# A change to a kernel

A Trainium2 kernel in Tile. Each change is traced through the code before it is run; then its result is given, and at the end why.

## The inputs

From the reference program:

~~~python
D_MODEL = 2048
BATCH = 1
SEQ = 512
DEPTH = 1
DEC_BATCH = 8
DEC_SEQ = 1
PAST_LEN = 4096
PAGE_SIZE = 128
MIX_WIDTH = D_MODEL
DN_WIDTH = MIX_WIDTH // 2
DN_HEADS = 8
DN_HEAD_DIM = DN_WIDTH // DN_HEADS
CONV_W = 4
CHUNK = 64
POOL_WIDTH = MIX_WIDTH - DN_WIDTH
POOL_WINDOWS = (2, 4, 8, 16)
N_POOL_GROUPS = len(POOL_WINDOWS)
POOL_GROUP = POOL_WIDTH // N_POOL_GROUPS
POOL_BUF = max(POOL_WINDOWS) - 1
D_FF = -(-8 * D_MODEL // (3 * 256)) * 256
IN_COLS = 4 * DN_WIDTH + 2 * DN_HEADS + POOL_WIDTH
EPS = 1e-6
kernel_name = "hymba_gdn_pool_decoder_step"
_drawn_inputs = setup_inputs
def setup_inputs(seed: int = 0) -> dict:
    key = jax.random.key(seed)
    ks = jax.random.split(key, 20)
    f32 = jnp.float32
    def nrm(k, shape, scale):
        return jax.random.normal(k, shape, f32) * scale
    x_prompt = nrm(ks[0], (BATCH, SEQ, D_MODEL), 1.0)
    x_sample = nrm(ks[1], (DEC_BATCH, DEC_SEQ, D_MODEL), 1.0)
    state_delta = nrm(ks[2], (DEPTH, DEC_BATCH, DN_HEADS, DN_HEAD_DIM, DN_HEAD_DIM), DN_HEAD_DIM ** -0.5)
    state_conv = nrm(ks[3], (DEPTH, DEC_BATCH, CONV_W - 1, 3 * DN_WIDTH), 1.0)
    state_pool = nrm(ks[4], (DEPTH, DEC_BATCH, POOL_BUF, POOL_WIDTH), 1.0)
    norm_mix = 1.0 + nrm(ks[5], (DEPTH, D_MODEL), 0.02)
    w_in = nrm(ks[6], (DEPTH, D_MODEL, IN_COLS), D_MODEL ** -0.5)
    conv_w = nrm(ks[7], (DEPTH, CONV_W, 3 * DN_WIDTH), CONV_W ** -0.5)
    a_log = jnp.log(jax.random.uniform(ks[8], (DEPTH, DN_HEADS), f32, 1.0, 16.0))
    dt = jnp.exp(jax.random.uniform(ks[9], (DEPTH, DN_HEADS), f32, math.log(1e-3), math.log(1e-1)))
    dt_bias = dt + jnp.log(-jnp.expm1(-dt))
    dn_norm = 1.0 + nrm(ks[10], (DEPTH, DN_HEAD_DIM), 0.02)
    w_pool = nrm(ks[11], (DEPTH, N_POOL_GROUPS, POOL_GROUP, POOL_GROUP), POOL_GROUP ** -0.5)
    pool_scale = 1.0 + nrm(ks[12], (DEPTH, POOL_WIDTH), 0.1)
    w_out = nrm(ks[13], (DEPTH, MIX_WIDTH, D_MODEL), (2 * DEPTH * MIX_WIDTH) ** -0.5)
    norm_ffn = 1.0 + nrm(ks[14], (DEPTH, D_MODEL), 0.02)
    w_gate_up = nrm(ks[15], (DEPTH, D_MODEL, 2 * D_FF), D_MODEL ** -0.5)
    w_down = nrm(ks[16], (DEPTH, D_FF, D_MODEL), (2 * DEPTH * D_FF) ** -0.5)
    norm_final = 1.0 + nrm(ks[17], (D_MODEL,), 0.02)
    return {"x_prompt": x_prompt, "x_sample": x_sample,
            "state_delta": state_delta, "state_conv": state_conv, "state_pool": state_pool,
            "norm_mix": norm_mix, "w_in": w_in, "conv_w": conv_w, "a_log": a_log,
            "dt_bias": dt_bias, "dn_norm": dn_norm, "w_pool": w_pool, "pool_scale": pool_scale,
            "w_out": w_out, "norm_ffn": norm_ffn, "w_gate_up": w_gate_up, "w_down": w_down,
            "norm_final": norm_final}
def setup_inputs(seed=0):
    import zlib
    import numpy as np
    out = dict(_drawn_inputs(seed))
    spreads = {}
    factors = {'dn_norm': 8.0, 'norm_ffn': 5.457, 'norm_final': 2.816}
    for name, (base, spread) in spreads.items():
        noise = np.random.default_rng([zlib.crc32(name.encode()), seed]).standard_normal(out[name].shape)
        drawn = base * np.exp(spread * noise) if base else spread * noise
        out[name] = __import__('jax').numpy.asarray(drawn.astype(out[name].dtype))
    for name, factor in factors.items():
        out[name] = (out[name] * factor).astype(out[name].dtype)
    return out
~~~

## The kernel

This version passes the check below. Parts that the changes do not touch are left out, as marked.

~~~python
from contextlib import ExitStack
import concourse.bass as bass
import concourse.tile as tile
from concourse import mybir
from concourse._compat import with_exitstack
from concourse.masks import make_identity
F32 = mybir.dt.float32
F32R = mybir.dt.float32r
I32 = mybir.dt.int32
AF = mybir.ActivationFunctionType
ALU = mybir.AluOpType
AX = mybir.AxisListType
PSUM = bass.MemoryType.PSUM
DRAM = bass.MemoryType.DRAM
P = 128
D = 2048
KT = D // P
NB = 8
SEQ = 512
NTOK = NB + SEQ
# ... lines 21 to 23 left out
FT = FF // P
EPS = 1e-6
POOLBUF = 15
CHUNKS = ((0, 264), (264, 520))
HALF = NTOK // 2
FP = FT // 2
SIZES = (7, 7, 8)
HG = 8
# ... lines 32 to 37 left out
class Weave:
# ... lines 39 to 42 left out
    def step(self):
# ... lines 44 to 56 left out
def decoder_kernel(ctx, tc, x_prompt, x_sample, state_delta, state_conv, state_pool, norm_mix, w_in,
# ... lines 58 to 63 left out
    dram = ctx.enter_context(tc.tile_pool(name="dram", bufs=1, space=DRAM))
    ps_mm = ctx.enter_context(tc.tile_pool(name="ps_mm", bufs=3, space=PSUM))
    ps_dn = ctx.enter_context(tc.tile_pool(name="ps_dn", bufs=5, space=PSUM))
    wpl = ctx.enter_context(tc.tile_pool(name="wpl", bufs=3))
# ... lines 68 to 71 left out
    c1 = c1s.enter_context(tc.tile_pool(name="c1", bufs=1, side="right"))
    def pst():
        return ps_dn.tile([P, 512], F32, tag="dn", name="dn")
# ... lines 75 to 105 left out
    mix = [mixa[:, k, :] for k in range(8)] + [mixb[:, k, :] for k in range(8)]
# ... lines 107 to 109 left out
    h_d = dram.tile([KT, P, NTOK], F32, name="h_d")
    a_d = dram.tile([FP, P, 8, HALF], F32, name="a_d")
    weave = Weave()
    def granule(view, k0, n, mcols, parts=None):
        raw = wpl.tile([P, HG * P], F32, tag="raw", name="raw")
        hi = wpl.tile([P, HG * P], F32R, tag="hi", name="hi")
        lo = wpl.tile([P, HG * P], F32R, tag="lo", name="lo")
        f = n * mcols
        def load():
            sp.dma_start(raw[:, :f].rearrange("p (k c) -> p k c", k=n), view[:, k0:k0 + n, :])
        def cut(eng, r=slice(0, f)):
            if eng is act:
                act.copy(hi[:, r], raw[:, r])
            else:
                dve.tensor_tensor(lo[:, r], raw[:, r], hi[:, r].bitcast(F32), op=ALU.subtract)
# ... lines 125 to 133 left out
    def weights(view, K, parts=None):
# ... lines 135 to 137 left out
        k0 = 0
        for n in sizes:
            hi, lo = granule(view, k0, n, P, parts)
# ... lines 141 to 144 left out
    def accumulators():
        return [ps_mm.tile([P, c1 - c0], F32, tag="mm", name="mm") for c0, c1 in CHUNKS]
    def step(acc, w, hi, lo, ci, k):
        c0, c1 = CHUNKS[ci]
# ... lines 149 to 152 left out
    def product(w, hi, lo, evict, skew=SKEW):
# ... lines 154 to 171 left out
        dve.tensor_tensor(lo, src, hi.bitcast(F32), op=ALU.subtract)
    def part(hk, half, k0=0, k1=8):
        return (mixa, mixb)[hk][:, k0:k1, HALF * half:HALF * half + HALF]
    def subtract(dst, a, b, eng=dve):
# ... lines 176 to 223 left out
    with tc.tile_pool(name="ph0", bufs=2) as ph0, tc.high_priority(offset=10 * AHEAD), tc.manual_schedule():
# ... lines 225 to 257 left out
        class Block:
# ... lines 259 to 264 left out
            def turn(self):
                self.pt = pt = pst()
                for kk in range(2):
                    for t in range(2):
                        c = 256 * kk + P * t
                        te.transpose(pt[:, c:c + P], xts[1 + 2 * self.ci + t][:, (self.k + kk) * P:(self.k + kk + 1) * P],
                                     ident)
            def fetch(self):
                act.copy(self.raw, self.pt.rearrange("p (k c) -> p k c", k=2))
# ... lines 274 to 291 left out
        hi3, lo3 = (ph0.tile([P, HG * P], F32R, name=f"{x}3", bufs=1) for x in ("hi", "lo"))
# ... lines 293 to 319 left out
        def first(ci, j):
# ... lines 321 to 324 left out
                acc_second[ci] = ps_mm.tile([P, CHUNKS[ci][1] - CHUNKS[ci][0]], F32, tag="mm", name="mm")
# ... lines 326 to 441 left out
    with ExitStack() as p1:
# ... lines 443 to 445 left out
        def d1tile(tag, shape, name, dtype=F32):
# ... lines 447 to 638 left out
        def decay(h):
# ... lines 640 to 642 left out
            for c in range(NCH):
                dve.scalar_tensor_tensor(dm[:, ck(c)], gcb[:, ck(c)], gcs[:, c, h:h + 1], mneg,
                                         op0=ALU.subtract, op1=ALU.min)
# ... lines 646 to 651 left out
        def keys(h):
            kT, nn = mixb[:, h % 4, 0:SEQ], mixb[:, 4 + h % 4, 0:SEQ]
            kd = kds[h] = d1tile("kd", [P, SEQ], "kd")
            _, dm = decay(h)
# ... lines 656 to 677 left out
            for q in range(4):
                r = slice(32 * q, 32 * q + 32)
                sp.dma_start(nd_d[h, q].rearrange("c s j -> s c j"), nn3[r, :, r])
            for q in range(4):
                r = slice(32 * q, 32 * q + 32)
                pool.memset(nn3[r, :, r], 0.0)
        def eliminate(b):
            hs = slice(4 * b, 4 * b + 4)
# ... lines 686 to 691 left out
            for t in range(31, 0, -1):
# ... lines 693 to 697 left out
                dve.tensor_tensor(u[:, 0:t, t:32], u[:, 0:t, t:32], tv, op=ALU.subtract)
# ... lines 699 to 703 left out
        def delta(h, qT, vT):
# ... lines 705 to 716 left out
            act.copy(xt_, xp)
# ... lines 718 to 752 left out
            S = None
            for c in range(NCH):
# ... lines 755 to 767 left out
                act.copy(W, wp[:, 0:P])
# ... lines 769 to 771 left out
                S2 = d1tile("S", [P, P], "S")
                if S is None:
                    dve.tensor_copy(S2, dp[:, 0:P])
                else:
                    dve.scalar_tensor_tensor(S2, S, egl[:, c, h:h + 1], dp[:, 0:P], op0=ALU.mult, op1=ALU.add)
                    te.matmul(op_[:, ck(c)], qts[:, ck(c)], S, start=True, stop=False)
                te.matmul(op_[:, ck(c)], aq[:, ck(c)], W, start=(S is None), stop=True)
                S = S2
# ... lines 780 to 792 left out
        def gate(h, on):
# ... lines 794 to 797 left out
            dve.scalar_tensor_tensor(mix[h][:, NB:NTOK], otp, dnw, mix[h][:, NB:NTOK], op0=ALU.mult, op1=ALU.mult)
# ... lines 799 to 836 left out
        def sample_out():
# ... lines 838 to 847 left out
            dve.tensor_tensor(us, vv, ks, op=ALU.subtract)
# ... lines 849 to 869 left out
        def conv_out():
            for half in range(2):
                pt = pst()
                te.transpose(pt[:96, 0:P], ccs[:, 4 * half:4 * half + 4, :].rearrange("p b t -> p (b t)"), ident)
                st = d1tile("st", [P, P], "st")
                dve.tensor_copy(st[:96, :], pt[:96, 0:P])
                for b in range(4):
                    act.dma_start(nc_sample[0, 4 * half + b, 2, :].rearrange("(t p) -> t p", p=P),
                                 st[24 * b:24 * b + 24, :])
# ... lines 879 to 881 left out
            st = d1tile("st", [P, P], "st")
            dve.tensor_copy(st[:72, :], pt[:72, 0:P])
            sp.dma_start(nc_prompt[0, 0].rearrange("j (t p) -> (j t) p", p=P), st[:72, :])
        def z_tile(h):
            w = weights(win_view(3072 + h * P), KT)
            def evict(ci, c0, c1, acc):
                act.activation(mix[h][:, c0:c1], acc, AF.Silu)
            product(w, xhk, xlk, evict)
        wpv = w_pool[0].rearrange("g (k p) c -> p g k c", p=P)
        def pool_tile(t, operands):
# ... lines 892 to 896 left out
            def evict(ci, c0, c1, acc):
                if ci == 0:
                    act.copy(pe0[:, 15:15 + 256], acc[:, NB:264])
                    act.copy(pcs[:, :, t], acc[:, 0:NB])
                else:
                    act.copy(pe0[:, 15 + 256:15 + 512], acc)
# ... lines 903 to 906 left out
            while d < win:
                lo = 15 - (win - 2 * d)
                nxt = d1tile("g3", [P, 528], "pes")
                dve.tensor_tensor(nxt[:, lo:527], cur[:, lo:527], cur[:, lo - d:527 - d], op=ALU.add)
# ... lines 911 to 913 left out
            pw = d1tile("s2", [P, NTOK], "pw")
            dve.scalar_tensor_tensor(pw[:, NB:NTOK], cur[:, 15:527], 1.0 / win, pe0[:, 15:527],
                                     op0=ALU.mult, op1=ALU.subtract)
            dve.tensor_tensor(pw[:, 0:NB], spv[:, :, t], pcs[:, :, t], op=ALU.add)
            dve.scalar_tensor_tensor(pw[:, 0:NB], pw[:, 0:NB], 1.0 / win, pcs[:, :, t],
                                     op0=ALU.mult, op1=ALU.subtract)
            hi, lo = operands(t)
            split(hi, lo, pw)
        def pool_mix(gi, dh, dl):
            hi, lo = granule(wpv[:, gi], 0, 2, 256)
            yield 1
            for mo in range(2):
                w = [(hi[:, k, mo * P:(mo + 1) * P], lo[:, k, mo * P:(mo + 1) * P]) for k in range(2)]
                m = 8 + 2 * gi + mo
                for ci, (c0, c1) in enumerate(CHUNKS):
                    acc = {ci: pst()[:, :c1 - c0]}
                    for k in range(2):
                        step(acc, w, dh, dl, ci, k)
                    with tc.high_priority(offset=AHEAD):
                        act.activation(mix[m][:, c0:c1], acc[ci], AF.Copy, scale=pscale(m - 8))
                    yield 1
        def pool_out():
            pt = pst()
            te.transpose(pt[:64, 0:P], pcs.rearrange("p b t -> p (b t)"), ident)
            st = d1tile("st", [P, P], "st")
            dve.tensor_copy(st[:64, :], pt[:64, 0:P])
            for b in range(NB):
                act.dma_start(np_sample[0, b, 14, :].rearrange("(t p) -> t p", p=P), st[8 * b:8 * b + 8, :])
# ... lines 942 to 944 left out
            st = d1tile("st", [P, P], "st")
            dve.tensor_copy(st[:120, :], pt[:120, 0:P])
            sp.dma_start(np_prompt[0, 0].rearrange("j (t p) -> (j t) p", p=P), st[:120, :])
        def qv_tiles(h):
            utf = utfs[h % 2].rearrange("p a c j -> p (a c) j")
            for q in range(4):
                r = slice(32 * q, 32 * q + 32)
# ... lines 952 to 958 left out
        for b in range(2):
            for h in range(4 * b, 4 * b + 4):
                qkv_tile(1, h, mixb[:, h % 4, 0:SEQ],
                         {0: ext_first, 1: ext_second}.get(h))
# ... lines 963 to 977 left out
        def operands(t):
            gi = t // 2
            if gi not in splits:
                tags = ("ext", "ext") if gi == 3 else (("aq", "vs"), ("qts", "xt_"))[gi % 2]
                dh = [d1tile(x, [P, NTOK], "dh", F32R) for x in tags]
                dl = [d1tile("kd", [P, NTOK], "dl", F32R) for _ in range(2)]
# ... lines 984 to 990 left out
        order = [*range(8), 14, 15, 12, 13, 10, 11, 8, 9]
        subtract(part(0, 1), part(0, 1), part(0, 0))
        for k in order[:14]:
            split(xhk[k], xlk[k], mix[k])
        w = weights(w_out[0].rearrange("(k p) c -> p k c", p=P)[:, :, 8 * P:9 * P], KT)
        acc_out = [ps_mm.tile([P, HALF], F32, tag="mm", name="mm") for _ in range(3)]
        def step_out(i, half):
            k = order[i]
            (wh, wl), c = w[k], slice(HALF * half, HALF * half + HALF)
# ... lines 1000 to 1004 left out
        for i in range(KT + SKEW):
            if i == 14:
                weave.finish(1)
                for k in order[14:]:
                    split(xhk[k], xlk[k], mix[k])
# ... lines 1010 to 1013 left out
            weave.step()
        mixed(2, 8)
        mixed(0, 2)
    pres.close()
    c1s.close()
    def stacked(name, bufs=1, side="left"):
        stack = ExitStack()
        return stack, stack.enter_context(tc.tile_pool(name=name, bufs=bufs, side=side, reuse_waits="tile"))
    f12s, f12 = stacked("f12", side="right")
    def form_tiles(pool_, name):
        return tuple(pool_.tile([P, 8, HALF], F32R, name=name + x) for x in "hl")
    b11, b21 = form_tiles(f12, "b11"), form_tiles(f12, "b21")
    t4s, t4p = stacked("t4p", side="right")
    sc0s, sc0 = stacked("sc0", side="right")
    p2as, p2a = stacked("p2a", side="right")
    sqa = p2a.tile([P, NTOK], F32, name="sqa")
    rb2 = p2a.tile([P, NTOK], F32, name="rb2")
    p2s, p2 = stacked("p2", side="right")
    cm = p2.tile([P, 3, HALF], F32, name="cmo")
    wov = w_out[0].rearrange("(k p) c -> p k c", p=P)
    forms = {"B11": (xh[:, 0:8, 0:HALF], xl[:, 0:8, 0:HALF]), "B21": (xh[:, 8:16, 0:HALF], xl[:, 8:16, 0:HALF]),
             "B22": (xh[:, 8:16, HALF:], xl[:, 8:16, HALF:]), "T1": (xh[:, 0:8, HALF:], xl[:, 0:8, HALF:]),
             "T2": b11, "T3": b21, "T4": form_tiles(t4p, "t4o")}
    wgv = w_gate_up[0].rearrange("(k p) c -> p k c", p=P)
    FORM = {"M1": ("A11", "B11"), "M2": ("A12", "B21"), "M3": ("S4", "B22"), "M4": ("A22", "T4"),
            "M5": ("S1", "T1"), "M6": ("S2", "T2"), "M7": ("S3", "T3")}
    FIRST = ("M1", "M2", "M4", "M7", "M6", "M5", "M3")
    LASTLY = ("M1", "M7", "M6", "M5", "M3", "M2", "M4")
    STEADY = ("M1", "M4", "M7", "M6", "M5", "M2", "M3")
    fb = mixb.rearrange("p k c -> p (k c)")
    quarters = mixa[:, 0:4, :].rearrange("p k c -> p (k c)").rearrange("p (q c) -> p q c", q=8)
    rows = [mix[m] for m in (4, 5, 10, 11, 12, 13, 14, 15)]
    def load_raw(src, t=None):
        if t is None:
            t = wpl.tile([P, HG * P], F32, tag="raw", name="raw")
        t = t[:, :src.shape[1] * P]
        sp.dma_start(t.rearrange("p (k c) -> p k c", c=P), src)
        return t
    def cut_raw(raw, pool_=wpl):
        n = raw.shape[1]
        hi = pool_.tile([P, HG * P], F32R, tag="hi", name="hi")[:, :n]
        lo = pool_.tile([P, HG * P], F32R, tag="lo", name="lo")[:, :n]
        act.copy(hi, raw)
        dve.tensor_tensor(lo, raw, hi.bitcast(F32), op=ALU.subtract)
        return [x.rearrange("p (k c) -> p k c", c=P) for x in (hi, lo)]
    def passes(acc, w, form, start=True, stop=True, ks=None):
        (wh, wl), (xf, xg) = w, forms[form]
        for k in ks or range(wh.shape[1]):
            te.matmul(acc, wh[:, k, :], xf[:, k, :], start=start and k == 0, stop=False)
            te.matmul(acc, wh[:, k, :], xg[:, k, :], start=False, stop=False)
            te.matmul(acc, wl[:, k, :], xf[:, k, :], start=False, stop=stop and k == wh.shape[1] - 1)
    class Pair:
        def __init__(self, view, out):
            self.view, self.out, self.raw, self.w, self.bank, self.between = view, out, {}, {}, {}, {}
        def load(self, name, t=None):
            self.raw[name] = load_raw(self.view(int(name[1]) - 1, int(name[2]) - 1), t)
        def cut(self, name, pool_=wpl):
            self.w[name] = cut_raw(self.raw[name], pool_)
        def add(self, name):
            r = self.raw
            a, b, dst, op = {"S3": ("A11", "A21", "A21", ALU.subtract), "S2": ("A22", "S3", "A22", ALU.subtract),
                             "S1": ("S2", "A11", "A11", ALU.add), "S4": ("A12", "S2", "A12", ALU.subtract)}[name]
            r[name] = r[dst]
            dve.tensor_tensor(r[name], r[a], r[b], op=op)
        def multiply(self, n):
            self.bank[n] = self.take()
            w, form = FORM[n]
            k0 = 0
            for k, task in self.between.get(n, ()):
                if k > k0:
                    passes(self.bank[n], self.w[w], form, stop=False, ks=range(k0, k))
                task()
                k0 = k
            passes(self.bank[n], self.w[w], form, ks=range(k0, self.w[w][0].shape[1]))
        def take(self):
            return pst()[:, :HALF]
        def combine(self, n):
            m1, u2, u3 = (cm[:, q, :] for q in range(3))
            b = self.bank
            if n == "M1":
                act.copy(m1, b[n])
            elif n == "M6":
                dve.tensor_tensor(u2, m1, b[n], op=ALU.add)
                dve.tensor_tensor(u3, u2, b["M7"], op=ALU.add)
                self.out(1, 0, u3, b["M4"])
            elif n == "M5":
                self.out(1, 1, u3, b[n])
                dve.tensor_tensor(u2, u2, b[n], op=ALU.add)
            elif n == "M2":
                self.out(0, 0, m1, b[n])
            elif n == "M3":
# ... lines 1105 to 1132 stand in the diff
            self.to, self.done = to, done
        def take(self):
            return ps_mm.tile([P, HALF], F32, tag="mm", name="mm")
        def add(self, name):
            r = self.raw
            a, b, dst, op = {"S3": ("A11", "A21", "A21", ALU.subtract), "S2": ("A22", "S3", "S3", ALU.subtract),
                             "S1": ("S2", "A11", "A11", ALU.add), "S4": ("A12", "S2", "S2", ALU.subtract)}[name]
            r[name] = r[dst]
            dve.tensor_tensor(r[name], r[a], r[b], op=op)
        def combine(self, n):
            m1, u2, u3 = (cm[:, q, :] for q in range(3))
            p = self.bank[n]
            def add(x, a, b=None):
                dve.tensor_tensor(x, a, x if b is None else b, op=ALU.add)
            if n == "M1":
                act.copy(m1, p)
                add(self.to(0, 0), m1)
            elif n == "M7":
                add(u3, p, m1)
            elif n == "M6":
                add(u3, p)
                add(u2, p, m1)
                add(self.to(1, 1), u3)
                add(self.to(1, 0), u3)
            elif n == "M5":
                add(self.to(1, 1), p)
                self.done(1, 1)
                add(u2, p)
                add(self.to(0, 1), u2)
            elif n == "M3":
                add(self.to(0, 1), p)
                self.done(0, 1)
            elif n == "M2":
                add(self.to(0, 0), p)
                self.done(0, 0)
# ... lines 1168 to 1174 stand in the diff
        for i, (q, n) in enumerate(steps):
            j = i % 7
            hook(q, j)
            if q + 1 < len(pairs):
# ... lines 1179 to 1198 stand in the diff
        act.activation(sg[:, i, c], sg[:, i, c], AF.Silu)
    def up_out(i, half, a, b):
        dve.tensor_tensor(quarters[:, 4 + 2 * i + half, :], a, b, op=ALU.add)
    def ffn_pair(fp, up):
        return Pair(lambda i, j: wgv[:, 8 * j:8 * j + 8, up * FF + (2 * fp + i) * P:up * FF + (2 * fp + i + 1) * P],
                    up_out if up else gate_out)
    gu = [ffn_pair(fp, up) for fp in range(FP) for up in range(2)]
    def gated(fp):
        dve.tensor_tensor(quarters[:, 0:4, :], quarters[:, 4:8, :],
                          sg.rearrange("p i (h c) -> p (i h) c", h=2), op=ALU.mult)
    def to_dram(fp):
        q = quarters
        pool.tensor_tensor(q[:, 4:8:2, :], q[:, 1:4:2, :], q[:, 0:2, :], op=ALU.subtract)
        pool.tensor_tensor(q[:, 5, :], q[:, 3, :], q[:, 4, :], op=ALU.subtract)
        pool.tensor_tensor(q[:, 7, :], q[:, 2, :], q[:, 5, :], op=ALU.subtract)
        pool.dma_start(a_d[fp], q)
    def sample_state(i):
        h, hf = divmod(i, 2)
        bs = slice(4 * hf, 4 * hf + 4)
# ... lines 1218 to 1232 left out
    def roots(half):
        pn = pst()
        for j, t0 in enumerate((0, P, HALF - P)):
            te.matmul(pn[:, 2 * j:2 * j + 2], sqa[:, HALF * half + t0:HALF * half + t0 + P], ones[:, 0:2],
# ... lines 1237 to 1243 left out
    def diagonals(rv):
        dg = p2a.tile([P, HALF], F32, tag="dg", name="dg", bufs=1)
        for j, (t0, n) in enumerate(((0, P), (P, P), (2 * P, HALF - 2 * P))):
            dve.tensor_scalar(dg[:, t0:t0 + n], ident[:, P - n:P], rv[:, j:j + 1], None, op0=ALU.mult)
        return dg
    def spread(half, dg):
        pb = pst()[:, :HALF]
        te.matmul(pb, ones, dg, start=True, stop=True)
        act.copy(rb2[:, HALF * half:HALF * half + HALF], pb)
# ... lines 1253 to 1256 left out
    def normed(hk, half, k0, k1, eng=dve):
        x, rb = part(hk, half, k0, k1), rb2[:, HALF * half:HALF * half + HALF]
        eng.tensor_tensor(x, x, rb.rearrange("p (o c) -> p o c", o=1).broadcast_to([P, k1 - k0, HALF]), op=ALU.mult)
    def mix_t1(k0, k1, eng=dve):
        x = part(0, 0, k0, k1)
        eng.tensor_tensor(x, part(0, 1, k0, k1), x, op=ALU.subtract)
    def cut_form(name, src, k0=0, k1=8):
        hi, lo = forms[name]
        cuts = [slice(k, k + 2) for k in range(k0, k1, 2)]
        for r in cuts:
            act.copy(hi[:, r, :], src[:, r, :])
        for r in cuts:
            dve.tensor_tensor(lo[:, r, :], src[:, r, :], hi[:, r, :].bitcast(F32), op=ALU.subtract)
    clock, ready, weigh = [0], [], []
    def out_pair(m0):
        def out(i, half, a, b):
            x = mix[m0 + i][:, HALF * half:HALF * half + HALF]
            dve.tensor_tensor(x, x, a, op=ALU.add)
            dve.tensor_tensor(x, x, b, op=ALU.add)
            if half:
                ready.append((m0 + i, clock[0]))
        return Pair(lambda i, j: wov[:, 8 * j:8 * j + 8, (m0 + i) * P:(m0 + i + 1) * P], out)
    def squares_out(now=False):
        while ready and (now or ready[0][1] + 1 < clock[0]):
            m, _ = ready.pop(0)
            sq = p2.tile([P, NTOK], F32, tag="sq", name="sq")
            act.activation(sq, mix[m], AF.Square)
            pool.dma_start(h_d[m], mix[m])
            (dve if now else pool).tensor_tensor(sqa, sqa, sq, op=ALU.add)
            weigh.append((m, clock[0] + 3))
        while weigh and (now or weigh[0][1] <= clock[0]):
            m, _ = weigh.pop(0)
            act.activation(mix[m], mix[m], AF.Copy, scale=nffn(m))
    PAIRS = (10, 12, 0, 2, 4, 6)
    ops = [out_pair(m) for m in PAIRS]
    last = out_pair(KT - 2)
    r21o = fb[:, 6 * NTOK:6 * NTOK + HG * P]
    xr = p2.tile([P, NTOK], F32, name="xr")
    sp.dma_start(xr, xs_d[8])
    raw9 = [load_raw(wov[:, 8 * k:8 * k + 8, 9 * P:10 * P]) for k in range(2)]
    ops[0].load("A11")
    w9 = [cut_raw(raw9[0]), cut_raw(raw9[1], sc0)]
    ops[0].load("A22")
    ops[0].load("A12")
    for k0 in (0, 6):
        for x in ("T2", "T4"):
            cut_form(x, part(1, int(x == "T2")), k0, k0 + 2)
    ops[0].load("A21", r21o)
    pool.dma_start(mix[9], xs_d[9])
    acc9 = [pst()[:, :HALF] for _ in range(3)]
    def add9(*parts):
        for x, c in parts:
            dve.tensor_tensor(mix[9][:, halves[c]], mix[9][:, halves[c]], acc9[x], op=ALU.add)
    passes(acc9[0], w9[0], "B11")
    ops[0].cut("A11")
    for x in ("T2", "T4"):
        cut_form(x, part(1, int(x == "T2")), 2, 6)
    for m in (10, 11):
        pool.dma_start(mix[m], xs_d[m])
    ops[0].cut("A22")
    ops[0].add("S3")
    halves = slice(0, HALF), slice(HALF, NTOK)
    for c in halves:
        dve.tensor_tensor(xr[:, c], xr[:, c], acc_out[0], op=ALU.add)
    for half, c in enumerate(halves):
        dve.tensor_tensor(mix[8][:, c], xr[:, c], acc_out[1 + half], op=ALU.add)
    act.activation(sqa, mix[8], AF.Square)
    pool.dma_start(h_d[8], mix[8])
    weigh.append((8, 0))
    add9((0, 0), (0, 1))
    passes(acc9[2], w9[0], "T1", stop=False)
    ops[0].add("S2")
    passes(acc9[1], w9[1], "B21")
    ops[0].cut("S3")
    add9((1, 0))
    passes(acc9[2], w9[1], "B22", start=False)
    cut_form("T3", part(0, 1))
    add9((2, 1))
    ready.append((9, 2))
    def between(q, j):
        clock[0] += 1
        squares_out()
        if j == 0 and q + 1 < len(ops):
            for m in (PAIRS[q + 1], PAIRS[q + 1] + 1):
                pool.dma_start(mix[m], xs_d[m])
        if q == len(ops) - 1:
            for x in {0: ("+A21",), 2: ("+A11",), 3: ("+A12",), 4: ("+A22",), 5: ("A11",), 6: ("A21",)}.get(j, ()):
                if x[0] == "+":
                    last.load(x[1:], r21o if x == "+A21" else None)
                else:
# ... lines 1347 to 1353 stand in the diff
    w = last.w
    def place(pair, name, hold):
        hi, lo = (hold.rearrange("p k c -> p (k c)")[:, j * HG * P:(j + 1) * HG * P] for j in range(2))
        raw = pair.raw[name]
        act.copy(hi, raw)
        dve.tensor_tensor(lo, raw, hi.bitcast(F32), op=ALU.subtract)
        pair.w[name] = [x.rearrange("p (k c) -> p k c", c=P) for x in (hi, lo)]
    def high(name, src, k):
        act.copy(forms[name][0][:, k:k + 2, :], src[:, k:k + 2, :])
    def low(name, src, k):
        hi, lo = forms[name]
        dve.tensor_tensor(lo[:, k:k + 2, :], src[:, k:k + 2, :], hi[:, k:k + 2, :].bitcast(F32), op=ALU.subtract)
    def stream(name, src, make, lag=1):
# ... lines 1367 to 1372 left out
    def minus(dst, a, b):
        def make(k):
            r = slice(k, k + 2)
            dve.tensor_tensor(dst[:, r, :], a[:, r, :], b[:, r, :], op=ALU.subtract)
        return make
    def add_to(i, half, acc):
        x = mix[KT - 2 + i][:, HALF * half:HALF * half + HALF]
        dve.tensor_tensor(x, x, acc, op=ALU.add)
    def finish(i, half, acc):
        c = slice(HALF * half, HALF * half + HALF)
        add_to(i, half, acc)
        sq = p2.tile([P, NTOK], F32, tag="sq", name="sq")[:, c]
        act.activation(sq, mix[KT - 2 + i][:, c], AF.Square)
        act.dma_start(h_d[KT - 2 + i][:, c], mix[KT - 2 + i][:, c])
# ... lines 1387 to 1389 left out
    last.cut("A12")
    gu[0].load("A21")
    passes(acc_a[0], w["A11"], "B11")
    last.cut("A22", sc0)
    gu[1].load("A11")
    passes(acc_a[1], w["A21"], "B11")
# ... lines 1396 to 1399 left out
    place(gu[0], "A11", forms["T4"][0])
    gu[1].load("A21")
    passes(acc_b[0], w["A12"], "B21")
    total(*finish(0, 0, acc_b[0]))
    place(gu[0], "A21", forms["T4"][1])
    gu[0].load("A12")
    passes(acc_b[1], w["A22"], "B21")
    total(*finish(1, 0, acc_b[1]))
    weighted(0)
    passes(acc_c[0], w["A11"], "T1", stop=False, ks=range(6))
    rv = roots(0)
    passes(acc_c[0], w["A11"], "T1", stop=False, ks=range(6, 8))
    passes(acc_c[1], w["A21"], "T1", stop=False, ks=range(5))
    spread(0, diagonals(rv))
    gu[1].cut("A11")
    gu[0].load("A22")
    passes(acc_c[1], w["A21"], "T1", stop=False, ks=range(5, 8))
    passes(acc_c[0], w["A12"], "B22", start=False)
    forms["B11"], held = b11, forms["T4"]
    stream("B11", part(0, 0), lambda k: normed(0, 0, k, k + 2))
    total(*finish(0, 1, acc_c[0]))
    passes(acc_c[1], w["A22"], "B22", start=False)
    total(*finish(1, 1, acc_c[1]))
    gu[1].cut("A21")
    gu[1].load("A12")
    normed(1, 0, 0, 2)
    weighted(1)
    xs_.close()
    p2s.close()
    cms, cmp_ = stacked("cmp")
    cm = cmp_.tile([P, 3, HALF], F32, name="cm")
    sg = cmp_.tile([P, 2, NTOK], F32, name="sg")
    fls = {}
    for x in ("B22", "T1", "T2", "T3"):
        fls[x], fl = stacked("fl" + x)
        forms[x] = form_tiles(fl, x)
    forms["B21"] = b21
    def two():
        return [pst()[:, :HALF] for _ in range(2)]
    c0 = [ps_mm.tile([P, HALF], F32, tag="mm", name="mm") for _ in range(2)]
    a0 = two()
    halves = slice(0, HALF), slice(HALF, NTOK)
    w0, w1 = gu[0].w, gu[1].w
    passes(a0[0], w0["A11"], "B11")
# ... lines 1444 to 1446 left out
    passes(a0[1], w0["A21"], "B11", ks=range(7))
    dg = diagonals(rv)
    spread(1, dg)
    for k in range(0, 8, 2):
        high("B21", part(1, 0), k)
        low("B21", part(1, 0), k)
    passes(a0[1], w0["A21"], "B11", ks=range(7, 8))
    gu[0].cut("A12")
    gu[1].load("A22")
    a1 = two()
    passes(a1[0], w1["A11"], "B11")
    for j in range(2):
        for c in halves:
            act.copy(sg[:, j, c], a0[j])
    gu[0].cut("A22", sc0)
    gu[2].load("A11")
    passes(a1[1], w1["A21"], "B11")
# ... lines 1464 to 1466 left out
    stream("T1", part(0, 0), t1)
    for j in range(2):
        act.copy(cm[:, j, :], a1[j])
    h0 = two()
    passes(h0[0], w0["A12"], "B21")
    passes(h0[1], w0["A22"], "B21")
    stream("B22", part(1, 1), lambda k: normed(1, 1, k, k + 2))
    for j in range(2):
        gate_out(j, 0, sg[:, j, halves[0]], h0[j])
    passes(c0[0], w0["A11"], "T1", stop=False)
    passes(c0[1], w0["A21"], "T1", stop=False)
    c1 = [ps_mm.tile([P, HALF], F32, tag="mm", name="mm"), pst()[:, :HALF]]
    passes(c1[0], w1["A11"], "T1", stop=False)
    passes(c1[1], w1["A21"], "T1", stop=False)
    stream("T3", part(0, 1), minus(part(0, 1), part(1, 1), part(0, 1)))
    gu[1].cut("A12")
    gu[2].load("A22")
    place(gu[1], "A22", held[0])
    passes(c0[0], w0["A12"], "B22", start=False)
    passes(c0[1], w0["A22"], "B22", start=False)
    stream("T2", part(1, 1), minus(part(1, 1), part(1, 1), part(0, 0)))
    for j in range(2):
        gate_out(j, 1, sg[:, j, halves[1]], c0[j])
    gu[2].cut("A11")
    h1 = two()
    passes(h1[0], w1["A12"], "B21")
    passes(c1[0], w1["A12"], "B22", start=False)
    passes(h1[1], w1["A22"], "B21")
    passes(c1[1], w1["A22"], "B22", start=False)
    p2as.close()
    sc0s.close()
    t4s.close()
    fls["T4"], fl = stacked("flT4")
    t4h = fl.tile([P, 8, HALF], F32R, name="T4h")
    flls, fll = stacked("fll", side="right")
    forms["T4"] = (t4h, fll.tile([P, 8, HALF], F32R, name="T4l"))
    stream("T4", part(1, 0), minus(part(1, 0), part(1, 0), part(1, 1)))
    gu[2].load("A21", fb[:, 0:1024])
    gu[2].add("S3")
    up_out(0, 0, cm[:, 0, :], h1[0])
    gu[2].cut("A22")
    gu[2].load("A12")
    up_out(0, 1, cm[:, 0, :], c1[0])
    gu[2].cut("S3")
    gu[2].add("S2")
    up_out(1, 0, cm[:, 1, :], h1[1])
# ... lines 1513 to 1541 stand in the diff
            m, c0, c1, _ = ready.pop(0)
            x = mix[m][:, c0:c1]
            first = m == 2 * ORDER[0]
            sq = sq2 if first else wdp.tile([P, NTOK], F32, tag="sq", name="sq")
            act.activation(sq[:, c0:c1], x, AF.Square)
            act.activation(x, x, AF.Copy, scale=nfin(m))
            if not first:
                adding.append((sq[:, c0:c1], sq2[:, c0:c1]))
    def add_up(eng=dve):
        while adding:
            sq, total = adding.pop(0)
            eng.tensor_tensor(total, total, sq, op=ALU.add)
    def down_pair(part_, mp):
        q0, q1 = sum(SIZES[:part_]), sum(SIZES[:part_ + 1])
        def view(i, j):
            return wdq[:, q0:q1, j, (2 * mp + i) * P:(2 * mp + i + 1) * P]
        def to(i, half):
            return mix[2 * mp + i][:, HALF * half:HALF * half + HALF]
        def out(i, half, a, b):
            x = to(i, half)
            dve.tensor_tensor(x, x, a, op=ALU.add)
            dve.tensor_tensor(x, x, b, op=ALU.add)
            if half and part_ == len(SIZES) - 1:
                ready.append((2 * mp + i, 0, NTOK, clock[0]))
        def done(i, half):
            m, c = 2 * mp + i, slice(HALF * half, HALF * half + HALF)
            add_up()
            sq = wdp.tile([P, NTOK], F32, tag="sq", name="sq")[:, c]
            act.activation(sq, mix[m][:, c], AF.Square)
            act.activation(mix[m][:, c], mix[m][:, c], AF.Copy, scale=nfin(m))
            dve.tensor_tensor(sq2[:, c], sq2[:, c], sq, op=ALU.add)
        if part_ == len(SIZES) - 1 and mp == ORDER[-1]:
            return LastPair(view, to, done)
        return Pair(view, out)
# ... lines 1576 to 1618 stand in the diff
            to_dram(q // 2)
        if q % 2 == 1 and j in (0, 3) and q < 32:
            next(states[q // 2])
    rv, fins, smps = {}, [], {}
    def tile_(t):
        return slice(NB + P * t, NB + P * t + P)
    def token_roots(tiles, samples=False):
        pn = pst()
        n = len(tiles) + samples
        for j, t in enumerate(tiles):
            te.matmul(pn[:, 2 * j:2 * j + 2], sq2[:, tile_(t)], ones[:, 0:2], start=True, stop=True)
        if samples:
            ss = smps["ss"] = wdp.tile([P, P], F32, tag="sq", name="sqs")
# ... lines 1632 to 1634 left out
        sv = wdp.tile([P, 3], F32, tag="sv", name="sv", bufs=2)
        rs = wdp.tile([P, 3], F32, tag="rv", name="rv", bufs=2)
# ... lines 1637 to 1641 left out
    def tokens(t, pairs=((2, 3), (1, 0))):
        for pair in pairs:
            ot = (fins[0][1] if fins else wpl).tile([P, HG * P], F32, tag="ot" if fins else "raw", name="ot")
            for kg in pair:
                pt = pst()
                for kk in range(4):
                    te.transpose(pt[:, kk * P:(kk + 1) * P], mix[4 * kg + kk][:, tile_(t)], ident)
                o = ot[:, 512 * (kg % 2):512 * (kg % 2) + 512]
                if kg % 2 == 0:
                    act.activation(o, pt, AF.Copy, scale=rv[t])
                else:
                    dve.tensor_scalar(o, pt, rv[t], None, op0=ALU.mult)
            sp.dma_start(y_prompt[0][P * t:P * t + P, 512 * min(pair):512 * (max(pair) + 1)], ot)
    def sample_rows():
        xs = fins[0][1].tile([P, P], F32, name="xs", bufs=1)
        for m in range(2):
            dve.tensor_copy(xs.rearrange("p (b k) -> p k b", b=NB)[:, 8 * m:8 * m + 8, :], (mixa, mixb)[m][:, :, 0:NB])
        pt = pst()
        te.transpose(pt[:, 0:P], xs, ident)
        o = fins[0][1].tile([P, P], F32, name="os", bufs=1)
# ... lines 1662 to 1690 stand in the diff
    tokens(3)
    token_roots((0, 1), True)
    tokens(0)
    sample_rows()
    tokens(1)
    fins[0][0].close()
    for x in ("T1", "B22"):
        fls[x].close()
    cms.close()
    for x in (wds, flls, f12s):
        x.close()
_INS = ['x_prompt', 'x_sample', 'state_delta', 'state_conv', 'state_pool', 'norm_mix', 'w_in', 'conv_w',
        'a_log', 'dt_bias', 'dn_norm', 'w_pool', 'pool_scale', 'w_out', 'norm_ffn', 'w_gate_up', 'w_down',
# ... lines 1704 to 1707 left out
def kernel(**inputs):
# ... lines 1709 to 1715 left out
    for name in _INS:
        a = _np.ascontiguousarray(inputs[name])
        arrays[f"in_{name}_dram"] = a
        args.append(nc.dram_tensor(f"in_{name}_dram", a.shape, _mybir.dt.from_np(a.dtype), kind="ExternalInput").ap())
    for i, (shape, dtype) in enumerate(_OUTS):
        dt = _mybir.dt.from_np(_np.dtype(dtype))
        args.append(nc.dram_tensor(f"out_{i}_dram", shape, dt, kind="ExternalOutput").ap())
# ... lines 1723 to 1726 left out
~~~

## The check

Each version is built for the chip and then run in the instruction-level simulator with its race detector on. The run must end, and the outputs must be finite and agree with the reference within bounds. A version can fail by a data race, a semaphore race, a deadlock, NaN or inf, wrong values, a read of memory that it has not written, or a refusal by the build. The simulator fills memory that was never written with NaN and refuses most reads of bytes that still belong to an earlier tile. Tile gives a tile its slot at its first write; tiles of one tag take their slots in the order in which the code first writes them, while other ready work may be reordered; a deadlock over slots is found when the kernel is built. The race detector takes semaphore waits and drains, with what follows from them, as order. Queue order serves between TensorE's matmuls and transposes, except in the row-tile case below; on another engine it does not order a compute instruction's write after an earlier compute instruction's read, whatever the distance. It also counts as data races, when nothing orders them, two engines on one PSUM bank and 32-partition quadrant, reads included; two matmuls from different row tiles of one tiling mode into one bank and quadrant; and two Pool instructions in which different Q7 cores both read or both write the same 16 partitions, the cores being counted from each operand's start partition. A wait on an engine's compute instruction covers its earlier compute instructions. Most reads of SBUF or PSUM bytes last written under another tensor's name are refused, padding included.

## Change 1, to the kernel above

~~~diff
--- before.py
+++ after.py
@@ -1105,28 +1105,34 @@
                 self.out(0, 1, u2, b[n])
         def plain(self, hook):
             w = self.w
-            a, (b0, *c) = [pst()[:, :HALF] for _ in range(2)], [pst()[:, :HALF] for _ in range(3)]
+            a, c0 = [ps_mm.tile([P, HALF], F32, tag="mm", name="mm") for _ in range(2)], ps_mm.tile(
+                [P, HALF], F32, tag="mm", name="mm")
+            m = cm[:, 0, :], cm[:, 2, :]
+            hook(0)
             passes(a[0], w["A11"], "B11")
+            hook(1)
             passes(a[1], w["A21"], "B11")
-            hook(0)
-            for i in range(2):
-                act.copy(cm[:, i, :], a[i])
-            passes(b0, w["A12"], "B21")
-            passes(c[0], w["A11"], "T1", stop=False)
-            self.cut("A22")
-            hook(1)
-            self.out(0, 0, cm[:, 0, :], b0)
-            passes(c[1], w["A21"], "T1", stop=False)
+            act.copy(m[0], a[0])
             hook(2)
-            passes(c[0], w["A12"], "B22", start=False)
-            b1 = pst()[:, :HALF]
-            passes(b1, w["A22"], "B21")
+            passes(c0, w["A11"], "T1", stop=False)
+            act.copy(m[1], a[1])
             hook(3)
-            self.out(0, 1, cm[:, 0, :], c[0])
-            self.out(1, 0, cm[:, 1, :], b1)
-            passes(c[1], w["A22"], "B22", start=False)
+            c1 = pst()[:, :HALF]
+            passes(c1, w["A21"], "T1", stop=False)
             hook(4)
-            self.out(1, 1, cm[:, 1, :], c[1])
+            b = [pst()[:, :HALF] for _ in range(2)]
+            passes(b[0], w["A12"], "B21")
+            hook(5)
+            passes(b[1], w["A22"], "B21")
+            self.out(0, 0, m[0], b[0])
+            hook(6)
+            passes(c0, w["A12"], "B22", start=False)
+            self.out(1, 0, m[1], b[1])
+            hook(7)
+            passes(c1, w["A22"], "B22", start=False)
+            self.out(0, 1, m[0], c0)
+            hook(8)
+            self.out(1, 1, m[1], c1)
     class LastPair(Pair):
         def __init__(self, view, to, done):
             super().__init__(view, None)
@@ -1168,7 +1174,13 @@
             elif n == "M4":
                 add(self.to(1, 0), p)
                 self.done(1, 0)
-    def strassen(pairs, r21, hook, extra, order=FIRST):
+    def fourth(extra):
+        n = [0]
+        def where():
+            n[0] += 1
+            return extra if n[0] % 4 == 1 else wpl
+        return where
+    def strassen(pairs, r21, hook, where, order=FIRST):
         steps = [(q, n) for q in range(len(pairs)) for n in (order if q == len(pairs) - 1 else STEADY)]
         def block(i):
             return (pairs[steps[i][0]], FORM[steps[i][1]][0]) if i < len(steps) else (None, "")
@@ -1179,20 +1191,19 @@
                 swap = q + 2 == len(pairs) and order is FIRST
                 name = {0: "A21", 2: "A11", 3: "A12" if swap else "A22", 4: "A22" if swap else "A12"}.get(j)
                 if name:
-                    pairs[q + 1].load(name, r21 if name == "A21" else None)
+                    pairs[q + 1].load(name, r21(q + 1) if name == "A21" else None)
             (p, name), (p4, name4) = block(i + 3), block(i + 4)
-            pool_ = extra if i % 4 == 0 else wpl
             lastly = isinstance(p4 or p, LastPair)
             if name4 in ("S1", "S2", "S3") and not lastly:
                 p4.add(name4)
             if name and (name != "S4" or lastly):
-                p.cut(name, pool_)
+                p.cut(name, where())
             if name4 == "S4" or name4[:1] == "S" and lastly:
                 p4.add(name4)
             pairs[q].multiply(n)
             pairs[q].combine(n)
             if name == "S4" and not lastly:
-                p.cut(name, pool_)
+                p.cut(name, where())
     def gate_out(i, half, a, b):
         c = slice(HALF * half, HALF * half + HALF)
         dve.tensor_tensor(sg[:, i, c], a, b, op=ALU.add)
@@ -1347,7 +1358,7 @@
                     last.cut(x)
             if j == 5:
                 gu[0].load("A11")
-    strassen(ops, r21o, between, sc0, STEADY)
+    strassen(ops, lambda q: r21o, between, fourth(sc0), STEADY)
     for m in (KT - 2, KT - 1):
         pool.dma_start(mix[m], xs_d[m])
     acc_a, acc_b, acc_c = ([pst()[:, :HALF] for _ in range(2)] for _ in range(3))
@@ -1513,29 +1524,16 @@
     up_out(1, 1, cm[:, 1, :], c1[1])
     QUARTER = ("B11", "B12", "B21", "B22", "T1", "T2", "T3", "T4")
     wdq = w_down[0].rearrange("(q j p) c -> p q j c", j=2, p=P)
-    stage, spare, staged = [], [], {}
     def fetch(name, part_):
-        n = SIZES[part_]
-        staged[name] = []
-        for r in range(0, n, 2):
-            k = min(2, n - r)
-            if part_ == 0:
-                st = rows[len(spare) % len(rows)]
-                spare.append(name)
-            else:
-                st = stage[-1][1].tile([P, NTOK], F32, tag="st", name="st", bufs=7)
-            st = st.rearrange("p (k c) -> p k c", k=2)[:, 0:k, :]
-            fp = sum(SIZES[:part_]) + r
-            pool.dma_start(st, a_d[fp:fp + k, :, QUARTER.index(name), :].rearrange("k p c -> p k c"))
-            staged[name].append((r, st))
-    def fill(name, part_):
-        if name not in staged:
-            fetch(name, part_)
+        n, fp = SIZES[part_], sum(SIZES[:part_])
+        pool.dma_start(forms[name][1][:, 0:n, :].bitcast(F32),
+                       a_d[fp:fp + n, :, QUARTER.index(name), :].rearrange("k p c -> p k c"))
+    def fill(name, part_, k0=0, k1=8):
         hi, lo = forms[name]
-        for r, st in staged.pop(name):
-            k = st.shape[1]
-            act.copy(hi[:, r:r + k, :], st)
-            dve.tensor_tensor(lo[:, r:r + k, :], st, hi[:, r:r + k, :].bitcast(F32), op=ALU.subtract)
+        for k in range(k0, min(k1, SIZES[part_]), 2):
+            r = slice(k, min(k + 2, SIZES[part_]))
+            act.copy(hi[:, r, :], lo[:, r, :].bitcast(F32))
+            dve.tensor_tensor(lo[:, r, :], lo[:, r, :].bitcast(F32), hi[:, r, :].bitcast(F32), op=ALU.subtract)
     adding = []
     def squares(now=False):
         if ready and (now or ready[0][3] < clock[0]):
@@ -1576,43 +1574,40 @@
     ORDER = (3, 2, 5, 6, 7, 4, 0, 1)
     dps = [[down_pair(part_, mp) for mp in ORDER] for part_ in range(len(SIZES))]
     r21s = fb[:, 0:HG * P], sg.rearrange("p i c -> p (i c)")[:, 0:HG * P]
-    TAIL = {0: ("+A21",), 2: ("+A11",), 3: ("+A12",), 4: ("+A22",), 5: ("A11",), 6: ("A21",)}
-    LAST = {0: ("+A11", "+A21", "+A12", "T3"), 1: ("+A22", "B11"), 2: ("A11",), 3: ("T1", "A21"), 4: ("A12", "B21", "<B22")}
-    HEAD = {0: ("B22", "+A11", "+A22", "+A21"), 1: ("+A12",), 2: ("A11", "S3", "T2"), 3: ("A22",), 4: ("-S3", "S2")}
-    def turn(events, p, r21, part_=0):
+    TAIL = {0: ("+A21",), 2: ("+A11", "<T4"), 3: ("+A12", "<T3"), 4: ("+A22", "<T2"), 5: ("A11",), 6: ("A21", "T4")}
+    LAST = {0: ("n+A11", "n+A21", "T3"), 1: ("A12",), 2: ("n+A22", "A22", "<B11", "T2"), 3: ("n+A12", "nS3", "nA11"),
+            4: ("<T1", "nA22"), 5: ("B11",), 6: ("<B21",), 7: ("n-S3", "nS2", "T1"), 8: ("<B22",)}
+    HEAD = {1: ("B21:0",), 2: ("B21:4",), 3: ("B22:0",), 4: ("B22:4",)}
+    xcs, xcp = stacked("xc")
+    where = fourth(xcp)
+    def turn(events, part_, last=None, next_=None, r21=None):
         for x in events:
+            p = last
+            if x[0] == "n":
+                p, x = next_, x[1:]
             if x[0] == "+":
                 p.load(x[1:], r21 if x == "+A21" else None)
             elif x[0] in "A-":
-                p.cut(x.strip("-"))
+                p.cut(x.strip("-"), where())
             elif x[0] == "S":
                 p.add(x)
             elif x[0] == "<":
                 fetch(x[1:], part_)
+            elif x[-2] == ":":
+                k = int(x[-1])
+                fill(x[:-2], part_, k, k + 4)
             else:
                 fill(x, part_)
-    def run(pairs, r21, hook=None, order=FIRST, last=None):
-        if stage:
-            stage.pop()[0].close()
+    def run(pairs, r21, hook=None, order=FIRST, last=None, part_=0):
         def during(q, j):
             if hook:
                 hook(q, j)
             if last and q == len(pairs) - 1:
-                turn(TAIL.get(j, ()), last, r21)
-        xcs, xcp = stacked("xc")
-        strassen(pairs, r21, during, xcp, order)
-        xcs.close()
-        stage.append(stacked("st"))
-    def cross(part_, last, done=None, then=None):
-        r21, r21_ = r21s if part_ == 0 else r21s[1:] * 2
-        last.cut("A12")
-        fill("T4", part_)
-        last.plain(lambda step: turn(LAST[step], dps[part_][0], r21, part_))
-        if done:
-            done()
-        dps[part_][0].plain(lambda step: turn(HEAD[step], dps[part_][1], r21_, part_))
-        if then:
-            then()
+                turn(TAIL.get(j, ()), part_, last, None, r21(q + 1))
+        strassen(pairs, r21, during, where, order)
+    def cross(part_, last):
+        r21 = r21s[part_ > 0]
+        last.plain(lambda step: turn(LAST.get(step, ()), part_, last, dps[part_][0], r21))
     def hidden(q, j):
         if j == 1 and q % 2 == 0:
             gated(q // 2)
@@ -1662,29 +1657,37 @@
         dve.tensor_scalar(o, pt[:, 0:P], rv["s"], None, op0=ALU.mult)
         sp.dma_start(y_sample.rearrange("b s (k p) -> (b s k) p", p=P), o)
     def sums(q, j):
-        add_up(pool if q < 6 else dve)
+        add_up(pool if q < 7 else dve)
         squares()
         clock[0] += 1
     sss, ssp = stacked("ss", 2, "right")
     states = [sample_state(i) for i in range(16)]
-    run(gu[2:-1], r21s[0], hidden, STEADY, gu[-1])
+    run(gu[2:-1], lambda q: r21s[0], hidden, STEADY, gu[-1])
     sss.close()
     for m in (6, 7):
         pool.dma_start(mix[m], h_d[m])
-    cross(0, gu[-1], lambda: gated(FP - 1), lambda: to_dram(FP - 1))
-    for mp in ORDER[1:]:
-        for m in (2 * mp, 2 * mp + 1):
-            pool.dma_start(mix[m], h_d[m])
+    cross(0, gu[-1])
+    gated(FP - 1)
+    to_dram(FP - 1)
+    def heading(part_, hook=None):
+        def during(q, j):
+            if q == 0:
+                turn(HEAD.get(j, ()), part_)
+            if part_ == 0 and j == 1:
+                for m in (2 * ORDER[q + 1], 2 * ORDER[q + 1] + 1):
+                    pool.dma_start(mix[m], h_d[m])
+            if hook:
+                hook(q, j)
+        return during
     for part_ in range(1, len(SIZES)):
-        run(dps[part_ - 1][1:-1], r21s[1], None, STEADY, dps[part_ - 1][-1])
+        run(dps[part_ - 1][:-1], lambda q: r21s[1], heading(part_ - 1), STEADY, dps[part_ - 1][-1], part_)
         cross(part_, dps[part_ - 1][-1])
-    stage.pop()[0].close()
     wds, wdp = stacked("wd", side="right")
     sq2 = wdp.tile([P, NTOK], F32, name="sq2")
     lastp = dps[-1][-1]
     lastp.between["M4"] = [(0, lambda: token_roots((2, 3))), (4, lambda: tokens(2))]
-    run(dps[-1][1:], r21s[1], sums, LASTLY)
-    stage.pop()[0].close()
+    run(dps[-1], lambda q: r21s[1], heading(len(SIZES) - 1, sums), LASTLY)
+    xcs.close()
     for x in ("T4", "T3", "T2"):
         fls[x].close()
     fins.append(stacked("fin", 6))
~~~

### Trace

1. The diff, in its order.
- `plain`: `a` and `c0` move to `ps_mm` tag "mm" (3 slots), `c1` and `b` use `pst()`. Copies go to `cm` rows 0 and 2, and there are now nine hooks.
- `fourth`/`strassen`: the pool of each cut comes from a call counter, and `r21` becomes a function.
- The `ops` run uses `fourth(sc0)`.
- `fetch`/`fill`: the staging tiles go. A Pool DMA writes the `lo` half of a form through a bitcast, then `fill` cuts in place.
- `TAIL`, `LAST`, `HEAD`, `turn`, `run`, `cross`: new event tables, one pool `xc`.
- Driver: `dps[k][0]` now goes through `strassen` instead of `plain`. `mix` loads are spread, and `gated(FP-1)` and `to_dram(FP-1)` follow `cross(0)`. `sums` uses q < 7.

2. Cut slots. Is any cut placed before the last read of the tile whose slot it takes? Call n takes the slot of call n-4: one `xc` slot when n%4 is 1, else three `wpl` slots. In `strassen`, step i cuts block i+3, displacing block i-1, already multiplied. First run: 41 pairs, 287 steps, 284 calls. TAIL j=5 cuts A11 (call 285) over block 283; j=6 cuts A21 over 284, multiplied at j=4. LAST 1 cuts A12 over 285, LAST 2 cuts A22 over 286. LAST 3 cuts the next A11 over the last A11, whose T1 passes precede `hook(3)`. LAST 4 cuts A22 over A21, read last by `passes(c1, w["A21"], "T1", ...)`. LAST 7 cuts S3 over A12, read last in `passes(c0, w["A12"], "B22", ...)` before `hook(7)`. The next run's first cut, S2, displaces A22, done in `plain`. No slot cycle.

3. Raw slots, three in `wpl`. The last pair loads A11, A12, A22 at j=2, 3, 4. `n+A11` follows the cut of A11. `n+A22` at hook 2 stands before the cut of A22, but A12 was cut at hook 1, so a slot is free. `n+A12` at hook 3 follows the cut of A22. `n+A21` goes to `fb[:, 0:1024]`, or to `sg` once part_ > 0, where the last A21 was cut at j=6. This closes.

4. Forms overwritten too soon? STEADY multiplies B11, T4, T3, T2, T1, B21, B22 at j=0..6. `<T4` comes at j=2, `<T3` at j=3, `<T2` at j=4, each one step after its multiply. `<B11` at hook 2 follows both B11 products, `<T1` at hook 4 both T1, `<B21` at hook 6 both B21, `<B22` at hook 8 both B22. HEAD fills B21 at j=1, 2 and B22 at j=3, 4, before M2 at j=5 and M3 at j=6. With SIZES 7, the slices are 0:2, 2:4, 4:6, 6:7, inside the fetched `0:n`. T4 is filled at TAIL 6, T3 at LAST 0, T2 at LAST 2, B11 at LAST 5, T1 at LAST 7.

5. In-place fill: `act.copy(hi, lo.bitcast(F32))`, then the subtract writes `lo` from `lo` and `hi` at equal positions. The write trails the read element for element, and both are 4-byte SBUF operands. The DMA keeps F32 on both sides, so no cast arises.

6. DRAM and `gated`. Part 0 fetches a_d[0:7]. `to_dram(21)` comes after `cross(0)`, and part 2 fetches 14..21 much later still. `sg` is first overwritten as r21 in the dps run at q=0, j=0, after `gated(FP - 1)` in the code. `mix` loads at q=0..6 cover ORDER[1..7]; mix 6 and 7 are loaded before `cross`. This closes too.

7. PSUM in `plain`: three "mm" slots for `a[0]`, `a[1]`, `c0`. `a` is read by the two copies, `c0` by `self.out(0, 1, m[0], c0)`. The next allocations come in the last pair of the last run or in another `plain`, all later. Five "dn" slots hold `c1` and two `b`.

8. The square sums in the last run. Now `run(dps[-1], ...)` starts at pair ORDER[0]=3, m = 6 and 7, which previously went through `plain`. In which order do its rows enter `ready`? Old `plain` called `out(0, 1)` before `out(1, 1)`, so m=6 entered first. `Pair.combine` gives: M6 `self.out(1, 0, u3, ...)`, M5 `self.out(1, 1, u3, b[n])`, M2 `out(0, 0)`, M3 `out(0, 1)`. `out` appends when `half and part_ == len(SIZES) - 1`. So M5 at j=4 appends m=7, and M3 at j=6 appends m=6.

9. Does the seeding of `sq2` depend on that order? `first = m == 2 * ORDER[0]` is m == 6; only then is `sq = sq2`, so that ACT's Square writes `sq2`. For any other m a tile "sq" is written and `(sq, sq2)` goes on `adding`. Let the clock be C at entry. The hook of step 4 leaves C+5, and M5 appends (7, 0, 520, C+5). Step 5 tests C+5 < C+5, false, and leaves C+6. Step 6 tests C+5 < C+6, true: m=7 is popped, `first` is False, and `adding` receives (sq, sq2). M3 then appends m=6 with C+7. Step 7 (q=1, j=0) begins with `add_up(pool)`: `eng.tensor_tensor(total, total, sq, op=ALU.add)` with total = `sq2`.

10. Who has written `sq2` by then? It is created by `sq2 = wdp.tile([P, NTOK], F32, name="sq2")` just before the run, and no printed memset or copy follows. Its only seed is the m=6 Square, issued at step 8 (C+7 < C+8). The Pool add at step 7 is thus the first access and reads 520 columns that nothing wrote under that name. The hook order is program order, so the dependency tracker cannot move the later write ahead. Later the m=6 Square would overwrite the sum, also dropping row 7, but the read is met first.

11. Remaining places: `LastPair` in the final run keeps its load and add order, and `lambda q: r21s[1]` supplies the same buffer. `heading` passes part 2 to HEAD, 8 rows, filled in two halves of four. Nothing earlier stands out.

12. Weighing: the slot rotation, the form fetches and the in-place cuts close. The first pair's move from `plain` to `strassen` swaps rows 6 and 7 in `ready`, while the seeding test still names row 6. The Pool add therefore reads an unwritten `sq2` on every schedule. The forecast is a refused read of unwritten or foreign bytes.

Verdict before the run: it reads memory that it has not written, or goes out of bounds (chance of passing: 4 in 100).

### Result

The version read memory that it had not written, or went out of bounds.

~~~text
RuntimeError: Attempt to read data for sbuf tensor sq2_23398 (id: 2010) accessed memory that's potentially conflicting with
  - ub_16957 (line 1231, id: 1532)
  - s0_17416 (line 1229, id: 1567)
~~~

## Trying a fix

Steps 8 to 10 found this: sq2_23398 (id 2010) is read unseeded. ub_16957 and s0_17416, lines 1231 and 1229, are earlier tiles on its bytes, likely `sample_state`'s. The seed has to follow row 7, the first that `combine` now appends.

~~~diff
--- before.py
+++ after.py
@@ -1540,5 +1540,5 @@
             m, c0, c1, _ = ready.pop(0)
             x = mix[m][:, c0:c1]
-            first = m == 2 * ORDER[0]
+            first = m == 2 * ORDER[0] + 1
             sq = sq2 if first else wdp.tile([P, NTOK], F32, tag="sq", name="sq")
             act.activation(sq[:, c0:c1], x, AF.Square)
~~~

Row 7 is popped at step 6 and its Square writes all 520 columns of `sq2`. Row 6 is popped at step 8, takes an "sq" tile and is added at step 9, so every add follows the seed and both rows count once. No tile or byte is added. The risk left is a second fault in the last run or the final tokens, which the refused read may have hidden; the slots and the form fills were traced and close. Chance of passing: 88 in 100.

The patched version passed the check.

The run confirms that seeding from row 7 closes the refused read and that nothing later in the last run fails; the patched version was not run on a chip. The patch cures the fault, adds no wait or tile and gives up no part of the change. The test still fixes the first row by index. That the two conflicting tiles are `sample_state`'s was a marked guess at left-out lines.

## Why change 1 failed

The deciding rule is that an accumulator has to be written under its own name before the first add reads it. It comes from the check's refusal of bytes last written under another tensor's name.

In the passing kernel `plain` called `self.out(0, 1, ...)` before `self.out(1, 1, ...)`, and that order protected the seed. By the code a chip would be harmed too: the late Square of row 6 overwrites `sq2` and drops row 7 from the norm (not run).

The trace in hindsight. Steps 8 to 10 decided it, and their clock values hold when recounted. The result settles the doubt in step 10 about an unseen write to `sq2`. The patched version passed, which supports the slot, form and in-place closings of steps 2 to 7 in the simulator only.

To carry over. When work moves to a routine that finishes its outputs in another order, check every test that picks the first item by a fixed index, above all one that decides which item initialises an accumulator.
